# A change to a kernel

A Trainium2 kernel in Tile for eight cores. Each change is traced through the code before it is run; then its result is given, and at the end why.

## The inputs

From the reference program:

~~~python
D_MODEL = 1024
BATCH = 1
SEQ = 1024
DEPTH = 1
D_ATTN = D_MODEL // 2
HEAD_DIM_A = 64
N_HEADS_A = D_ATTN // HEAD_DIM_A
DILATED_BRANCHES = ((128, 1), (512, 4), (2048, 16))
BAND_BLOCK = 128
D_MLSTM = D_MODEL // 2
N_HEADS_M = 4
HEAD_DIM_M = D_MLSTM // N_HEADS_M
CONV_WIDTH = 4
MLSTM_CHUNK = 128
D_MIX = D_ATTN + D_MLSTM
PROJ_WIDTHS = (D_ATTN, D_ATTN, D_ATTN, D_MLSTM, D_MLSTM, D_MLSTM, N_HEADS_M, N_HEADS_M)
N_EXPERTS = 32
TOP_K = 4
D_EXPERT = D_MODEL
SWIGLU_LIMIT = 7.0
SWIGLU_ALPHA = 1.702
MOE_BLOCK = 128
DEEPNORM_ALPHA = (2 * DEPTH) ** 0.25
DEEPNORM_BETA = (8 * DEPTH) ** -0.25
LN_EPS = 1e-5
RMS_EPS = 1e-6
kernel_name = "hymba_dilated_mlstm_moe_deepnorm"
~~~

The reference program's inputs, by name, type and shape, before any split over the cores:

~~~text
x: bfloat16 [1, 1024, 1024]
w_in: bfloat16 [1, 1024, 3080]
conv_w: bfloat16 [1, 4, 512]
conv_b: bfloat16 [1, 512]
w_mq: bfloat16 [1, 4, 128, 128]
w_mk: bfloat16 [1, 4, 128, 128]
b_igate: bfloat16 [1, 4]
b_fgate: bfloat16 [1, 4]
mnorm_g: bfloat16 [1, 512]
w_out: bfloat16 [1, 1024, 1024]
ln1_g: bfloat16 [1, 1024]
ln1_b: bfloat16 [1, 1024]
w_router: bfloat16 [1, 1024, 32]
b_router: bfloat16 [1, 32]
w_gate: bfloat16 [1, 32, 1024, 1024]
b_gate: bfloat16 [1, 32, 1024]
w_up: bfloat16 [1, 32, 1024, 1024]
b_up: bfloat16 [1, 32, 1024]
w_down: bfloat16 [1, 32, 1024, 1024]
b_down: bfloat16 [1, 32, 1024]
ln2_g: bfloat16 [1, 1024]
ln2_b: bfloat16 [1, 1024]
~~~

## The kernel

This version passes the check below. Parts that the changes do not touch are left out, as marked.

~~~python
import numpy as np
import concourse.bass as bass
from concourse import mybir
from concourse.replica_groups import PhysicalAddress, get_dma_mask_from_physical, logical_to_physical_core_id
BF = mybir.dt.bfloat16
F32 = mybir.dt.float32
U32 = mybir.dt.uint32
I32 = mybir.dt.int32
CAP = 256
SYNC = mybir.DependencyInfo(mybir.DependencyClass.Sync, mybir.DependencyReason.SCHED_ONLY)
ALU = mybir.AluOpType
ACT = mybir.ActivationFunctionType
# ... lines 13 to 67 left out
def kernel(tc, ins, outs):
# ... lines 69 to 83 left out
    with tc.sbuf_pool(name="wpool", bufs=4) as wpool, tc.sbuf_pool(name="keep", bufs=1) as keep, tc.sbuf_pool(name="b16", bufs=2) as b16p:
# ... lines 85 to 94 left out
        idb = idt[:]
# ... lines 96 to 171 left out
        for o, nm, k in ((0, "b_gate", 32), (32, "b_up", 32), (64, "b_down", 32), (96, "mnorm_g", 4), (100, "ln1_g", 8), (108, "ln1_b", 8),
                         (116, "conv_w", 4), (120, "conv_b", 1)):
            src = ins[nm][0]
# ... lines 175 to 192 left out
        def xpose(t):
            p = ps(BF, [128, 8, 128])
            for d in range(8):
                nc.tensor.transpose(p[:, d, :], xs[:, t, 128 * d:128 * d + 128], idb)
# ... lines 197 to 210 left out
        nc.tensor.transpose(pcol[:], rows[:], idb)
# ... lines 212 to 230 left out
        def score(o, q, k, mask, first):
            nc.tensor.matmul(o, idb, mask, start=first, stop=False, skip_group_check=True)
# ... lines 233 to 266 left out
        mm_ = tc.manual_schedule(engines={mybir.EngineType.PE, mybir.EngineType.DVE, mybir.EngineType.Activation})
# ... lines 268 to 275 left out
        for w in range(4):
            nc.vector.tensor_scalar(dg[:, w, :], idb, cols[:, 116 + w:117 + w], None, ALU.mult)
# ... lines 278 to 280 left out
        for tl, nm in ((g1, "ln1_g"), (b1, "ln1_b")):
            nc.sync.dma_start(out=tl[:], in_=ins[nm][0].partition_broadcast(128))
        wts = {}
        def load_w(i, pool, parts=((0, 4), (4, 8))):
            e, nm = i // 3, ("w_gate", "w_up", "w_down")[i % 3]
            if (e, nm) not in wts:
                wts[e, nm] = pool.tile([128, 8, 1024], BF, name="wt", tag="b16" if pool is b16p else "wt")
            return [nc.sync.dma_start(out=wts[e, nm][:, a:b, :], in_=ins[nm][0, e, 128 * a:128 * b, :].rearrange("(k p) c -> p k c", p=128))
# ... lines 289 to 301 left out
        nc.vector.tensor_tensor(sel, idb[0:48, 0:16], idb[0:48, 16:32], ALU.add)
        nc.vector.tensor_tensor(sel, sel, idb[0:48, 32:48], ALU.add)
# ... lines 304 to 309 left out
        def gates_lf(pg):
            nc.vector.tensor_scalar(gi, pg[:, :, bass.ds(hd, 1)].squeeze(2), bigf[:, 0:1], None, ALU.add)
            nc.vector.tensor_scalar(gf, pg[:, :, bass.ds(hd + 4, 1)].squeeze(2), bigf[:, 1:2], None, ALU.add)
# ... lines 313 to 317 left out
            nc.vector.tensor_tensor_scan(lfp[:, 1:8], lf[:, 0:7], zer[:].to_broadcast([128, 7]), 0.0, ALU.add, ALU.add)
# ... lines 319 to 329 left out
        def gates_rows():
            p = ps()
            nc.tensor.matmul(p[0:48, 0:128], T3, idb, start=True, stop=True)
# ... lines 333 to 340 left out
        def conv(h):
# ... lines 342 to 349 left out
            nc.vector.scalar_tensor_tensor(xcT[:, hs], pc[:], cols[:, 120:121], sg[:], ALU.add, ALU.mult)
# ... lines 351 to 358 left out
        def vtok_a():
            p1 = ps(BF, [128, 8, 128])
            for t in range(8):
                nc.tensor.transpose(p1[:, t, :], vT[:, 128 * t:128 * t + 128], idb)
            nc.scalar.copy(va[:, 0, :, 0:64], p1[:, :, 0:64])
            return p1
        def vtok_b():
            p2 = ps(BF, [128, 2, 8, 64])
            for r in range(4):
                for b in range(2):
                    nc.tensor.transpose(p2[:, 0, 2 * r + b, :], vT[0:64, bass.ds(r + 512 * b, 128, step=4)], idb[0:64, 0:64])
            for b in range(8):
                nc.tensor.transpose(p2[:, 1, b, :], vT[0:64, bass.ds(b, 128, step=8)], idb[0:64, 0:64])
# ... lines 372 to 395 left out
        def bpost2(hh):
            for h in (hh,):
                Xh = s2p.tile([128, 4, 128], F32, name="X", tag="s2")
                Rh = s2p.tile([128, 4, 128], F32, name="R", tag="s2")
                for c in range(4):
                    nc.vector.scalar_tensor_tensor(Xh[:, c, :], mTf, bj[:, 4 * h + c:4 * h + c + 1], Bb[:, 4 * h + c, :], ALU.add, ALU.subtract)
# ... lines 402 to 418 left out
        def maxrow(h):
            p = ps()
            for b in range(4):
                nc.tensor.matmul(p[0:1, 128 * b:128 * b + 128], mtb[:, 4 * h + b:4 * h + b + 1], idb, start=b == 0, stop=b == 3, skip_group_check=True)
# ... lines 423 to 456 left out
        def S(g):
            cur, tot = groups[g]
            p = ps()
            for (kk, qq, mm, vt, outsl, n), off in cur:
                score(p[:, off:off + n], kk, qq, mm, off == 0)
# ... lines 462 to 464 left out
        def PV(g):
            cur, pt = groups[g]
            for (kk, qq, mm, vt, outsl, n), off in cur:
# ... lines 468 to 521 left out
        def state(h):
# ... lines 523 to 525 left out
            for c in range(4 * h, min(7, 4 * h + 4)):
                if c == 0:
                    nc.vector.tensor_copy(C[:, 1, :], p[:, 0, :])
                else:
                    nc.vector.scalar_tensor_tensor(C[:, c + 1, :], C[:, c, :], dcol[:, c:c + 1], p[:, c % 4, :], ALU.mult, ALU.add)
# ... lines 531 to 547 left out
        def router_pe():
# ... lines 549 to 552 left out
            nc.vector.tensor_tensor(cbr[:], pgb[:, 32:64], brt[:], ALU.add)
# ... lines 554 to 576 left out
        mm_ = tc.manual_schedule(engines={mybir.EngineType.PE, mybir.EngineType.DVE, mybir.EngineType.Activation, mybir.EngineType.Pool})
# ... lines 578 to 655 left out
        def busy(n, src):
            for i in range(n):
                nc.tensor.matmul(warm[:], idb, src, start=True, stop=True, skip_group_check=True)
        mm_ = tc.manual_schedule(engines={mybir.EngineType.PE})
# ... lines 660 to 671 left out
        mm_ = tc.manual_schedule(engines={mybir.EngineType.PE, mybir.EngineType.DVE, mybir.EngineType.Activation})
# ... lines 673 to 684 left out
        for dma in zeros + load_w(4, b16p, ((2, 5),)):
            tc.add_manual_dep(dma.ins, sqis[0].ins.name, SYNC, reason="the exchange of the features goes first")
# ... lines 687 to 705 left out
        def resid(h):
            hs = slice(512 * h, 512 * h + 512)
            nc.vector.scalar_tensor_tensor(z[:, hs], xo[:, hs], ALPHA, pys[h][:], ALU.mult, ALU.add)
        def ztr(h):
            pt_ = ps(F32, [128, 4, 128])
            for d in range(4):
                nc.tensor.transpose(pt_[:, d, :], z[:, 512 * h + 128 * d:512 * h + 128 * d + 128], idf)
            nc.scalar.copy(hT[:, 4 * h:4 * h + 4], pt_[:])
        pl = ps(F32, [128, 32])
        def router(h):
            for d in range(4 * h, 4 * h + 4):
                nc.tensor.matmul(pl[:], hT[:, d, :], gwr[:, d, :], start=d == 0, stop=d == 7)
        wout(0, 0)
        wout(1, 0)
        wout(0, 1)
        resid(0)
        nc.vector.bn_stats(st1[:, 0, :], z[:, 0:512])
        wout(1, 1)
        ztr(0)
        resid(1)
        nc.vector.bn_stats(st1[:, 1, :], z[:, 512:1024])
        ztr(1)
        router(0)
        router(1)
        mv1 = mx_.tile([128, 2], F32, name="mv1")
        nc.vector.bn_aggr(mv1[:], st1[:].rearrange("p a b -> p (a b)"))
        rstd1 = mx_.tile([128, 1], F32, name="rstd1")
        nc.scalar.activation(rstd1[:], mv1[:, 1:2], ACT.Ln, bias=epsl[:])
        nc.scalar.activation(rstd1[:], rstd1[:], ACT.Exp, scale=-0.5)
        nmu = mx_.tile([128, 1], F32, name="nmu")
        nc.vector.tensor_scalar(nmu[:], mv1[:, 0:1], -1.0, None, ALU.mult)
        zg1 = hres
        lg = mx_.tile([128, 32], F32, name="lg")
        v8 = mx_.tile([128, 8], F32, name="v8")
        H = [slice(512 * h, 512 * h + 512) for h in range(2)]
        nc.vector.scalar_tensor_tensor(zg1[:, H[0]], z[:, H[0]], mv1[:, 0:1], g1[:, H[0]], ALU.subtract, ALU.mult)
        nc.vector.scalar_tensor_tensor(hb[:, H[0]], zg1[:, H[0]], rstd1[:], b1[:, H[0]], ALU.mult, ALU.add)
        nc.vector.scalar_tensor_tensor(lg[:], cg[:], nmu[:], pl[:], ALU.mult, ALU.add)
        nc.vector.scalar_tensor_tensor(lg[:], lg[:], rstd1[:], cbr[:], ALU.mult, ALU.add)
        nc.vector.max(v8[:], lg[:])
        nm = mx_.tile([128, 1], F32, name="nm")
        nc.vector.tensor_scalar(nm[:], v8[:, 0:1], -1.0, None, ALU.mult)
        ex = mx_.tile([128, 32], F32, name="ex")
        last_exp = nc.scalar.activation(ex[:], lg[:], ACT.Exp, bias=nm[:])
        nc.scalar.preload_act_table_set("sigmoid_and_others")
        nc.vector.scalar_tensor_tensor(zg1[:, H[1]], z[:, H[1]], mv1[:, 0:1], g1[:, H[1]], ALU.subtract, ALU.mult)
        gsum = mx_.tile([128, 1], F32, name="gsum")
        nc.vector.scalar_tensor_tensor(gts[:], lg[:], v8[:, 3:4], ex[:], ALU.is_ge, ALU.mult, accum_out=gsum[:])
        nc.vector.reciprocal(gsum[:], gsum[:])
        last_g = nc.vector.tensor_scalar(gts[:], gts[:], gsum[:], None, ALU.mult)
        nc.vector.scalar_tensor_tensor(hb[:, H[1]], zg1[:, H[1]], rstd1[:], b1[:, H[1]], ALU.mult, ALU.add)
        nc.vector.scalar_tensor_tensor(hres[:], zg1[:], rstd1[:], b1[:], ALU.mult, ALU.add)
        mm_.__exit__(None, None, None)
        dump("gts", gts[:])
        dump("h", hres[:])
        nc.gpsimd.tensor_copy(V[:], vals)
        s2c.__exit__(None, None, None)
        ptp.__exit__(None, None, None)
        f4c.__exit__(None, None, None)
        b2c.__exit__(None, None, None)
        mix.__exit__(None, None, None)
        poc.__exit__(None, None, None)
        psc.__exit__(None, None, None)
        with tc.sbuf_pool(name="w2", bufs=1) as w2, tc.sbuf_pool(name="moe", bufs=1) as mo, tc.sbuf_pool(name="moe2", bufs=2) as mo2, \
                tc.sbuf_pool(name="sp", bufs=3) as sp, \
                tc.psum_pool(name="psg", bufs=2) as psg, tc.psum_pool(name="psd", bufs=4) as psd, tc.psum_pool(name="pst", bufs=2) as pst:
            NE = (mybir.EngineType.PE, mybir.EngineType.DVE, mybir.EngineType.Activation)
            bias3 = mo.tile([128, 96], F32, name="bias3")
            nc.scalar.copy(bias3[:], cols[:, 0:96])
            nc.scalar.activation(bias3[:, 32:64], cols[:, 32:64], ACT.Identity, bias=1.0)
            def wb(e):
                return lambda j, t: wts[e, ("w_gate", "w_up", "w_down")[j]][:, :, 128 * t:128 * t + 128], lambda j, t: bias3[:, 32 * j + 8 * e + t:32 * j + 8 * e + t + 1]
            gw = mo.tile([128, 8, CAP], BF, name="gw")
            uw = mo.tile([128, 8, CAP], BF, name="uw")
            sw = mo.tile([128, 8, CAP], BF, name="sw")
            yw = mo.tile([128, 8, CAP], BF, name="yw")
            for tl in (gw, uw):
                nc.scalar.mul(tl[:].rearrange("p a b -> p (a b)"), cb[:, 1024:3072], 0.0)
            xg = [mo.tile([128, 1024], BF, name=f"xg{k}") for k in range(8)]
            G4 = mo.tile([128, 8, 4], F32, name="G4")
            M4 = mo.tile([128, 8, 4], BF, name="M4")
            pos = mo.tile([128, 8, 4], F32, name="pos")
            gat = mo.tile([128, 8], F32, name="gat")
# ... lines 789 to 795 stand in the diff
                for i in range(n):
                    nc.tensor.matmul(warm2[:, 0:w], idb, cb[:, 0:w], start=True, stop=True, skip_group_check=True)
            def slots(S, pidx, e, h, k0):
                for r in range(8):
                    nc.tensor.matmul(pidx, S[:, r, 128 * h:128 * h + 128], V[:, r, e, :], start=(r == 0 and h == 0), stop=r == 7,
                                     skip_group_check=True)
                    if e < 2 and h == 0:
                        busy2(1, 192)
            def index(sx, ixo, n=2):
                nc.vector.tensor_tensor(ixo, sx[:, 0:n, 0], sx[:, 0:n, 1], ALU.add)
            def index2(sx, ixo, iso, gto, ac, n=2):
                nc.vector.tensor_tensor(gto, sx[:, 0:n, 2], sx[:, 0:n, 3], ALU.add)
                nc.vector.scalar_tensor_tensor(ac, sx[:, 0:n, 4], 1.0, slot_neg[:, 0:n], ALU.subtract, ALU.mult)
                nc.vector.tensor_tensor(iso, ac, ixo, ALU.add)
            with tc.collective(replica_groups=GROUPS, shared_outs=[gall[:], hall[0:1024, :]], sems=3) as cc:
                i0 = cc.remote_dma_broadcast_einops(hall[0:1024, 0:384], hb[:, 0:384], remote_sem=cc.sems[2], repeat="R p c -> S (R p) c")
                i1 = cc.remote_dma_broadcast_einops(gall[:], gts[:], remote_sem=cc.sems[0], repeat="R p c -> S p R c")
                i2 = cc.remote_dma_broadcast_einops(hall[0:1024, 384:1024], hb[:, 384:1024], remote_sem=cc.sems[1], repeat="R p c -> S (R p) c")
                cc.wait_inc(cc.sems[0], i1, acquire=[gall[:]])
                cc.wait_inc(cc.sems[2], i0, acquire=[hall[0:1024, 0:384]])
                cc.wait_inc(cc.sems[1], i2, acquire=[hall[0:1024, 384:1024]])
            man = tc.manual_schedule(engines=set(NE) | {mybir.EngineType.Pool})
            man.__enter__()
            m4 = nc.vector.tensor_scalar(M4[:], gall[:, :, bass.ds(pid * 4, 4)], 0.0, None, ALU.is_gt)
            nc.vector.tensor_copy(G4[:], gall[:, :, bass.ds(pid * 4, 4)])
            for dma in load_w(4, b16p, ((5, 8),)):
                tc.add_manual_dep(dma.ins, m4.ins.name, SYNC, reason="the exchange of h goes first")
            pp = pst.tile([128, 8, 4], F32, name="pp", tag="pst")
            nc.tensor.matmul(pp[:], tri_s, M4[:], start=True, stop=False, skip_group_check=True)
            for r in range(7):
                nc.tensor.matmul(pp[:, r + 1:8, :], ones_b, M4[:, r:r + 1, :].to_broadcast([128, 7 - r, 4]), start=False, stop=r == 6, skip_group_check=True)
            pcn = pst.tile([1, 4], F32, name="pcn", tag="pst")
            for r in range(8):
                nc.tensor.matmul(pcn[:], ones_b[:, 0:1], M4[:, r, :], start=r == 0, stop=r == 7)
            nc.vector.scalar_tensor_tensor(pos[:], pp[:], 1.0, M4[:], ALU.add, ALU.mult)
            nc.gpsimd.tensor_copy(V[:, :, :, 2], G4[:])
            nc.gpsimd.tensor_tensor(V[:, :, :, 3], G4[:], V[:, :, :, 2], ALU.subtract)
            def onehot(e, S, r0, r1, eng=nc.vector):
                for r in range(r0, r1):
                    eng.tensor_scalar(S[:, r, :], iota_c, pos[:, r, e:e + 1], None, ALU.is_equal)
            def find(e, S, sx):
                pidx = psd.tile([128, 2, 5], F32, name="pidx", tag="psd")
                for h in range(2):
                    slots(S, pidx[:, h, :], e, h, 0)
                return lambda: nc.vector.tensor_copy(sx[:], pidx[:])
            def locate(e, sx):
                sl = slice(2 * e, 2 * e + 2)
                index(sx, ix[:, sl])
                index2(sx, ix[:, sl], ixs[:, sl], gat[:, sl], acol[:, sl])
            def new_S():
                return sp.tile([128, 8, CAP], BF, name="S"), mo2.tile([128, 2, 5], F32, name="sx")
            def gather(k):
                return nc.gpsimd.indirect_dma_start(out=xg[k][:], out_offset=None, in_=hall[:, :],
# ... lines 849 to 861 stand in the diff
                        if both:
                            nc.vector.tensor_copy(o[:, 0:4], p[:, 0:4])
                            nc.scalar.copy(o[:, 4:8], p[:, 4:8])
                        else:
                            nc.vector.tensor_copy(o, p[:])
                return xgT, finish
            def gu(W3, bias, t, xgT, W, rr, pre=(), post=()):
                p = psg.tile([128, 2, CAP], F32, name="pg", tag="psg")
                for j in range(2):
                    for d in range(8):
                        nc.tensor.matmul(dyn(p[:, j, 0:W], rr, "PE"), W3(j, t)[:, d], dyn(xgT[:, d, 0:W], rr, "PE"),
                                         start=(j == 0 and d == 0), stop=d == 7, skip_group_check=True)
                g, u, s = gw[:, t, 0:W], uw[:, t, 0:W], sw[:, t, 0:W]
                for f in pre:
                    f()
                nc.vector.tensor_scalar(dyn(g, rr, "DVE"), dyn(p[:, 0, 0:W], rr, "DVE"), bias(0, t), 7.0, ALU.add, ALU.min)
                nc.scalar.activation(dyn(u, rr, "ACT"), dyn(p[:, 1, 0:W], rr, "ACT"), ACT.Identity, bias=bias(1, t))
                nc.scalar.activation(dyn(s, rr, "ACT"), dyn(g, rr, "ACT"), ACT.Sigmoid, scale=1.702)
                for f in post:
                    f()
            def pair(t0, t1, W):
                g, u, s = gw[:, t0:t1, 0:W], uw[:, t0:t1, 0:W], sw[:, t0:t1, 0:W]
                return (lambda: nc.vector.tensor_scalar(u, u, -6.0, 8.0, ALU.max, ALU.min),
                        lambda: nc.vector.tensor_tensor(u, u, g, ALU.mult),
                        lambda: nc.vector.tensor_tensor(s, s, u, ALU.mult))
            def gate_up(W3, bias, xgT, W, rr, mid=lambda t: None, last=lambda: None):
                p01, p23, p45, p6, p7 = (pair(a, b, W) for a, b in ((0, 2), (2, 4), (4, 6), (6, 7), (7, 8)))
                pre = {2: p01[:1], 4: p23[:1], 6: p45[:1], 7: p6[:1]}
                post = {2: p01[1:2], 3: p01[2:], 4: p23[1:2], 5: p23[2:], 6: p45[1:2], 7: (p45[2], p6[1])}
                for t in range(8):
                    gu(W3, bias, t, xgT, W, rr, pre.get(t, ()), post.get(t, ()))
                    mid(t)
                last()
                for f in (p7[0], p6[2], p7[1], p7[2]):
                    f()
            def dn(W3, bias, dts, W, rr):
                pd = {}
                def mm(dt, ts):
                    if dt not in pd:
                        pd[dt] = psd.tile([128, 512], F32, name="pd", tag="psd")
                    for t in ts:
                        nc.tensor.matmul(dyn(pd[dt][:, 0:W], rr, "PE"), W3(2, dt)[:, t], dyn(sw[:, t, 0:W], rr, "PE"),
                                         start=t == 0, stop=t == 7)
                def out_(dt):
                    nc.scalar.activation(dyn(yw[:, dt, 0:W], rr, "ACT"), dyn(pd[dt][:, 0:W], rr, "ACT"), ACT.Identity, bias=bias(2, dt))
                for dt in dts[:3]:
                    mm(dt, range(7))
                for dt in dts[:3]:
                    mm(dt, [7])
                    out_(dt)
                for dt in dts[3:]:
                    mm(dt, range(8))
                    out_(dt)
            def fin(e, c, blocks):
                prev = dve = mul = None
                for h, gcol, icol, ye in blocks:
                    p = pst.tile([128, 4, 128], BF, name="pf", tag="pst")
                    for d in range(4):
                        nc.tensor.transpose(p[:, d, :], yw[:, 4 * c + d, 128 * h:128 * h + 128], idb)
                    o = ye[:, 512 * c:512 * c + 512]
                    if h == 0:
                        dve = nc.vector.tensor_scalar(o, p[:].rearrange("p a b -> p (a b)"), gcol, None, ALU.mult)
                    else:
                        mul = nc.scalar.mul(o, p[:].rearrange("p a b -> p (a b)"), gcol)
                    sc = nc.gpsimd.indirect_dma_start(out=ypart[c][:, :], out_offset=bass.IndirectOffsetOnAxis(ap=icol, axis=0),
                                                      in_=o, in_offset=None, compute_op=ALU.add)
                    if prev is not None:
                        tc.declare_no_dep(sc.ins, prev.ins, reason="the two blocks of an expert hold different rows")
                    prev = sc
                return dve, mul
            def blocks(e):
                return [(h, gat[:, 2 * e + h:2 * e + h + 1], ixs[:, 2 * e + h:2 * e + h + 1], xg[2 * e + h]) for h in range(2)]
            S0 = sp.tile([128, 8, CAP], BF, name="S")
            sx0 = mo.tile([128, 2, 5], F32, name="sx0")
            onehot(0, S0, 7, 8, nc.gpsimd)
            onehot(0, S0, 0, 7)
# ... lines 938 to 943 stand in the diff
            locate(0, sx0)
            for k in range(2):
                gather(k)
            S1, sx1 = new_S()
            onehot(1, S1, 0, 8)
            find(1, S1, sx1)()
            locate(1, sx1)
            for k in range(2, 4):
                last_gather = gather(k)
            for dma in load_w(5, b16p):
                tc.add_manual_dep(dma.ins, last_gather.ins.name, SYNC, reason="the gathers go first")
            ixf = mo.tile([128, 1], U32, name="ixf")
            ixsf = mo.tile([128, 1], U32, name="ixsf")
            gatf = mo.tile([128, 1], F32, name="gatf")
            acf = mo.tile([128, 1], F32, name="acf")
            nmax = nc.values_load(cnt[:, 4:5], min_val=0, max_val=1024, skip_runtime_bounds_check_because="a count of the 1024 tokens")
            with tc.If(nmax > CAP):
                with tc.For_i(0, 24, 1) as k:
                    left = nc.values_load(rem[:].rearrange("o a b -> o (a b)")[:, bass.ds(k, 1)], min_val=-1024, max_val=1024,
                                          skip_runtime_bounds_check_because="a count of the 1024 tokens less a multiple of 128 up to 896")
                    with tc.If(left > 0):
                        e = k // 6
                        xf = xg[7]
                        for kk in range(4, 7):
                            nc.gpsimd.memset(xg[kk][:, 0:1], 0.0)
                        bd_ = mo2.tile([128, 3, 8], F32, name="bd_")
                        for j in range(3):
                            nc.vector.tensor_copy(bd_[:, j, :], bias3[:, bass.ds(e * 8 + 32 * j, 8)])
                        pd_ = mo2.tile([128, 8], F32, name="pd_")
                        nc.vector.tensor_scalar(pd_[:], pos[:, :, bass.ds(e, 1)].squeeze(2), blk128[:, bass.ds(k % 6 + 2, 1)], None, ALU.subtract)
                        Vd = mo2.tile([128, 8, 5], BF, name="Vd")
                        nc.vector.tensor_copy(Vd[:], V[:, :, bass.ds(e, 1), :].squeeze(2))
                        S = sp.tile([128, 8, CAP], BF, name="S")
                        for r in range(8):
                            nc.vector.tensor_scalar(S[:, r, 0:128], iota_c[:, 0:128], pd_[:, r:r + 1], None, ALU.is_equal)
                        pidx = psd.tile([128, 1, 5], F32, name="pidx", tag="psd")
                        for r in range(8):
                            nc.tensor.matmul(pidx[:, 0, :], S[:, r, 0:128], Vd[:, r, :], start=r == 0, stop=r == 7)
                        sx = mo2.tile([128, 2, 5], F32, name="sx")
                        nc.vector.tensor_copy(sx[:, 0:1], pidx[:])
                        index(sx, ixf[:], 1)
                        index2(sx, ixf[:], ixsf[:], gatf[:], acf[:], 1)
                        nc.gpsimd.indirect_dma_start(out=xf[:], out_offset=None, in_=hall[:, :],
                                                     in_offset=bass.IndirectOffsetOnAxis(ap=ixf[:], axis=0))
                        xt, fx = tr([xf])
                        fx()
                        def wcols(nm, t):
                            return ins[nm][0, bass.ds(e, 1), :, bass.ds(128 * t, 128)].rearrange("o (k p) c -> p (o k) c", p=128)
                        n = 128
                        with tc.For_i(0, 8, 1) as t:
                            w = w2.tile([128, 2, 8, 128], BF, name="wf", tag="wt")
                            p = psg.tile([128, 2, CAP], F32, name="pg", tag="psg")
                            for j, nm in enumerate(("w_gate", "w_up")):
                                nc.sync.dma_start(out=w[:, j], in_=wcols(nm, t), allow_slow_non_contiguous=True)
                                for d in range(8):
                                    nc.tensor.matmul(p[:, j, 0:n], w[:, j, d, :], xt[:, d, 0:n], start=(j == 0 and d == 0), stop=d == 7, skip_group_check=True)
                            g, u, sg = gw[:, 0, 0:n], uw[:, 0, 0:n], gw[:, 1, 0:n]
                            nc.vector.tensor_scalar(g, p[:, 0, 0:n], bd_[:, 0, bass.ds(t, 1)], 7.0, ALU.add, ALU.min)
                            nc.scalar.activation(u, p[:, 1, 0:n], ACT.Identity, bias=bd_[:, 1, bass.ds(t, 1)])
                            nc.scalar.activation(sg, g, ACT.Sigmoid, scale=1.702)
                            nc.vector.tensor_scalar(u, u, -6.0, 8.0, ALU.max, ALU.min)
                            nc.vector.tensor_tensor(u, u, g, ALU.mult)
                            nc.vector.tensor_tensor(sw[:, bass.ds(t, 1), 0:n].squeeze(1), sg, u, ALU.mult)
                        with tc.For_i(0, 8, 1) as t:
                            w = w2.tile([128, 8, 128], BF, name="wf", tag="wt")
                            p = psd.tile([128, 512], F32, name="pd", tag="psd")
                            nc.sync.dma_start(out=w[:], in_=wcols("w_down", t), allow_slow_non_contiguous=True)
                            for d in range(8):
                                nc.tensor.matmul(p[:, 0:n], w[:, d, :], sw[:, d, 0:n], start=d == 0, stop=d == 7)
                            nc.scalar.activation(yw[:, bass.ds(t, 1), 0:n].squeeze(1), p[:, 0:n], ACT.Identity, bias=bd_[:, 2, bass.ds(t, 1)])
                        for c in range(2):
                            fin(0, c, [(0, gatf[:], ixsf[:], xf)])
            def early():
                for dma in load_w(6, w2):
                    tc.add_manual_dep(dma.ins, last_gather.ins.name, SYNC, reason="the gathers go first")
                for tl in (sw, yw):
                    nc.gpsimd.memset(tl[:], 0.0)
                busy2(3, 512)
            def fetch(e, sx):
                locate(e, sx)
                for k in range(2 * e, 2 * e + 2):
                    gather(k)
            engs = {"PE": nc.tensor, "DVE": nc.vector, "ACT": nc.scalar}
            regs = []
            def extent(e):
                n = nc.values_load(cnt[:, e:e + 1], engines=NE, min_val=1, max_val=CAP,
                                   skip_runtime_bounds_check_because="the count is clamped to 1..CAP when it is written")
                rr = {}
# ... lines 1032 to 1041 stand in the diff
            onehot(2, S2, 0, 8)
            S3, sx3 = new_S()
            for e in range(4):
                nxt = []
                def mid(t):
                    if e and t in (1, 2):
                        fin(e - 1, t - 1, blocks(e - 1))
                    if e == 0 and t == 0:
                        find(2, S2, sx2)()
                        fetch(2, sx2)
                        onehot(3, S3, 0, 8)
                    if e == 0 and t == 2:
                        find(3, S3, sx3)()
                        fetch(3, sx3)
                    if t == 4 and e < 3:
# ... lines 1057 to 1063 stand in the diff
                if e < 3:
                    fx()
                    dn(*wb(e), range(8), CAP, regs[e])
                for i in ((7, 8, 9), (10, 11), (), ())[e]:
                    load_w(i, b16p if i == 11 else wpool)
                if e == 1:
                    for tl, nm in ((g2, "ln2_g"), (b2, "ln2_b")):
                        dma = nc.sync.dma_start(out=tl[:], in_=ins[nm][0].partition_broadcast(128))
                        tc.add_manual_dep(dma.ins, last_gather.ins.name, SYNC, reason="the gathers go first")
            man.__exit__(None, None, None)
            rsum_ = b16p.tile([128, 2, 8, 512], BF, name="rsum", tag="b16")
            oall_ = w2.tile([128, 8, 1024], BF, name="oall", tag="wt")
            rsum = [rsum_[:, c] for c in range(2)]
            zh, zl = xg[0], xg[1]
            with tc.collective(replica_groups=GROUPS, shared_outs=[rsum[0][:], rsum[1][:]], shared_ins=[ypart[0][:, :], ypart[1][:, :]], sems=2) as cc:
                incs = []
                for c in range(2):
                    dn(*wb(3), range(4 * c, 4 * c + 4), CAP, regs[3])
                    last_dve, last_mul = fin(3, c, blocks(3))
                    if c:
                        with tc.issue_after(last_mul.ins):
                            nc.scalar.preload_act_table_set("natural_log_exp_and_others")
                    incs.append(cc.remote_dma_broadcast_einops(rsum[c][:], ypart[c][0:1024, :], remote_sem=cc.sems[c],
                                                               rearrange="R (S p) c -> S p R c"))
                for c in range(2):
                    cc.wait_inc(cc.sems[c], incs[c], acquire=[rsum[c][:]], acquire_for_writing=[ypart[c][:, :]])
            with tc.issue_after(last_dve.ins):
                nc.vector.tensor_scalar(zh[:], hres[:], ALPHA, None, ALU.mult)
                dzl = nc.vector.scalar_tensor_tensor(zl[:], hres[:], ALPHA, zh[:], ALU.mult, ALU.subtract)
            with tc.issue_after(dzl.ins):
                nc.vector.memset(oall_[:], 0.0)
            st = mo.tile([128, 3, 6], F32, name="st")
            spans = [(0, 0, 512), (1, 0, 256), (1, 256, 512)]
            pzs = []
            for c, a, b in spans:
                p = psd.tile([128, 512], F32, name="pz", tag="psd")
                for i, r in enumerate((zh, zl)):
                    nc.tensor.matmul(p[:, 0:b - a], idb, r[:, 512 * c + a:512 * c + b], start=i == 0, stop=False, skip_group_check=True)
                pzs.append(p[:, 0:b - a])
            warm = psg.tile([128, 512], F32, name="warm", tag="psg")
            for r in range(3):
                nc.tensor.matmul(warm[:], idb, zl[:, 0:512], start=True, stop=True, skip_group_check=True)
            for k, (c, a, b) in enumerate(spans):
                for r in range(8):
                    nc.tensor.matmul(pzs[k], idb, rsum[c][:, r, a:b], start=False, stop=r == 7, skip_group_check=True)
                if c == 0:
                    warm = psg.tile([128, 512], F32, name="warm", tag="psg")
                    for r in range(5):
                        nc.tensor.matmul(warm[:], idb, rsum[0][:, r, :], start=True, stop=True, skip_group_check=True)
                nc.vector.bn_stats(st[:, k, :], pzs[k])
            mv = mo.tile([128, 2], F32, name="mv")
            nc.vector.bn_aggr(mv[:], st[:].rearrange("p a b -> p (a b)"))
            nmu = mo.tile([128, 1], F32, name="nmu")
            nc.vector.tensor_scalar(nmu[:], mv[:, 0:1], -1.0, None, ALU.mult)
            rstd = mo.tile([128, 1], F32, name="rstd")
            nmr = mo.tile([128, 1], F32, name="nmr")
            ob = mo.tile([128, 1024], BF, name="ob")
            with tc.manual_schedule(engines={mybir.EngineType.DVE, mybir.EngineType.Activation}):
                nc.scalar.activation(rstd[:], mv[:, 1:2], ACT.Ln, bias=epsl[:])
                nc.scalar.activation(rstd[:], rstd[:], ACT.Exp, scale=-0.5)
                nc.scalar.mul(nmr[:], nmu[:], rstd[:])
                for o in (slice(0, 256), slice(256, 512)):
                    nc.scalar.activation(ob[:, o], pzs[0][:, o], ACT.Identity, bias=nmr[:], scale=rstd[:])
                zc = hres[:, 512:1024]
                for k in (1, 2):
                    o = slice(256 * k - 256, 256 * k)
                    nc.vector.scalar_tensor_tensor(zc[:, o], pzs[k], mv[:, 0:1], g2[:, 256 * k + 256:256 * k + 512], ALU.subtract, ALU.mult)
                nc.vector.scalar_tensor_tensor(ob[:, 512:1024], zc, rstd[:], b2[:, 512:1024], ALU.mult, ALU.add)
                for o in (slice(0, 256), slice(256, 512)):
                    nc.vector.tensor_tensor(ob[:, o], ob[:, o], g2[:, o], ALU.mult)
                    nc.vector.tensor_tensor(ob[:, o], ob[:, o], b2[:, o], ALU.add)
            for cs in (slice(512, 1024), slice(0, 512)):
                nc.sync.dma_start(out=out[0, 0:128, cs], in_=ob[:, cs])
            cuts = [slice(512, 1024), slice(0, 256), slice(256, 512)]
            with tc.collective(replica_groups=GROUPS, shared_outs=[oall_[:]], sems=6) as cc:
                for arm in tc.SwitchCoreId([mybir.EngineType.Pool], n=128):
                    rank, pa, mask = _to_rank0(arm)
                    if rank == 0:
                        cc.wait_entry_barrier(synchronizes=[oall_[:]])
                    for c, cs in enumerate(cuts if rank else ()):
# ... lines 1144 to 1154 left out
~~~

## The check

Each version is built for the chip and then run in the instruction-level simulator with its race detector on. The run must end, and the outputs must be finite and agree with the reference within bounds. A version can fail by a data race, a semaphore race, a deadlock, NaN or inf, wrong values, a read of memory that it has not written, or a refusal by the build. The simulator fills memory that was never written with NaN and refuses most reads of bytes that still belong to an earlier tile. Tile gives a tile its slot at its first write; tiles of one tag take their slots in the order in which the code first writes them, while other ready work may be reordered; a deadlock over slots is found when the kernel is built. The race detector takes semaphore waits and drains, with what follows from them, as order. Queue order serves between TensorE's matmuls and transposes, except in the row-tile case below; on another engine it does not order a compute instruction's write after an earlier compute instruction's read, whatever the distance. It also counts as data races, when nothing orders them, two engines on one PSUM bank and 32-partition quadrant, reads included; two matmuls from different row tiles of one tiling mode into one bank and quadrant; and two Pool instructions in which different Q7 cores both read or both write the same 16 partitions, the cores being counted from each operand's start partition. A wait on an engine's compute instruction covers its earlier compute instructions. Most reads of SBUF or PSUM bytes last written under another tensor's name are refused, padding included.

## Change 1, to the kernel above

~~~diff
--- before.py
+++ after.py
@@ -789,7 +789,7 @@
             ix = mo.tile([128, 8], U32, name="ix")
             ixs = mo.tile([128, 8], U32, name="ixs")
             acol = mo.tile([128, 8], F32, name="acol")
-            cnt = mo.tile([1, 8], I32, name="cnt")
+            cnt = mo.tile([1, 12], I32, name="cnt")
             rem = mo.tile([1, 4, 6], I32, name="rem")
             warm2 = psg.tile([128, 512], F32, name="warm2", tag="psg")
             def busy2(n, w):
@@ -849,13 +849,16 @@
                                                     in_offset=bass.IndirectOffsetOnAxis(ap=ix[:, k:k + 1], axis=0))
             def dyn(ap, rr, eng):
                 return ap.shape_from_register(rr[eng]) if rr else ap
-            def tr(xs_, both=True):
+            def tr(xs_, both=True, rr=None):
                 xgT = mo2.tile([128, 8, CAP], BF, name="xgT")
                 evict = []
                 for h, xh in enumerate(xs_):
                     p = pst.tile([128, 8, 128], BF, name="pt", tag="pst")
                     for d in range(8):
-                        nc.tensor.transpose(p[:, d, :], xh[:, 128 * d:128 * d + 128], idb)
+                        if h and rr:
+                            nc.tensor.matmul(p[:, d, :].shape_from_register(rr), xh[:, 128 * d:128 * d + 128], idb.shape_from_register(rr), is_transpose=True)
+                        else:
+                            nc.tensor.transpose(p[:, d, :], xh[:, 128 * d:128 * d + 128], idb)
                     evict.append((xgT[:, :, 128 * h:128 * h + 128], p))
                 def finish():
                     for o, p in evict:
@@ -938,6 +941,7 @@
             take0 = find(0, S0, sx0)
             nc.vector.tensor_scalar(cnt[:, 0:4], pcn[:], 1.0, float(CAP), ALU.max, ALU.min)
             nc.vector.reduce_max(cnt[:, 4:5], pcn[:], axis=AX.X)
+            nc.vector.tensor_scalar(cnt[:, 8:12], cnt[:, 0:4], -128.0, 1.0, ALU.add, ALU.max)
             nc.vector.tensor_tensor(rem[:], pcn[:].unsqueeze(2).to_broadcast([1, 4, 6]), blk128[0:1, 2:8].unsqueeze(1).to_broadcast([1, 4, 6]), ALU.subtract)
             busy2(3, 512)
             take0()
@@ -1032,10 +1036,14 @@
                 for nm, en in engs.items():
                     rr[nm] = en.shape_register(e)
                     en.move_shape([rr[nm]], [[(1, n)]])
+                m = nc.values_load(cnt[:, 8 + e:9 + e], engines=(mybir.EngineType.PE,), min_val=1, max_val=CAP - 128,
+                                   skip_runtime_bounds_check_because="the count is clamped to 1..CAP - 128 when it is written")
+                rr["second"] = nc.tensor.shape_register(4 + e)
+                nc.tensor.move_shape([rr["second"]], [[(1, m)]])
                 regs.append(rr)
             early()
             extent(0)
-            xt, fx = tr(xg[0:2])
+            xt, fx = tr(xg[0:2], rr=regs[0]["second"])
             busy2(4, 512)
             fx()
             S2, sx2 = new_S()
@@ -1057,7 +1065,7 @@
                         extent(e + 1)
                 def last():
                     if e < 3:
-                        nxt.extend(tr(xg[2 * e + 2:2 * e + 4], both=False))
+                        nxt.extend(tr(xg[2 * e + 2:2 * e + 4], both=False, rr=regs[e + 1]["second"]))
                 gate_up(*wb(e), xt, CAP, regs[e], mid, last)
                 if nxt:
                     xt, fx = nxt
~~~

### Trace

1. The diff, in its order.
 - `cnt` grows from [1, 8] to [1, 12] I32, which is 32 bytes more per partition in pool `mo`.
 - `tr` gains `rr=None`. For `h` = 1 with a register, the eight transposes into `p[:, d, :]` (tag `pst`, PSUM) become `matmul(..., is_transpose=True)`, with output and identity both shaped by the register.
 - DVE writes `cnt[:, 8:12]` from `cnt[:, 0:4]`: add -128, then max with 1.
 - `extent(e)` loads `cnt[:, 8 + e:9 + e]` on PE, takes `shape_register(4 + e)` and sets it to (1, m).
 - The first `tr` gets `regs[0]["second"]`; the `tr` in `last()` gets `regs[e + 1]["second"]`.

2. `cnt` widening. The old tile used columns 0:4 and 4:5. The new columns 8..11 are the last four of twelve, so `cnt[:, 8 + e:9 + e]` for e = 3 is column 11, in bounds. Thirty-two bytes is small growth, and no total is needed.

3. The new DVE instruction. Who writes its input before it reads? `nc.vector.tensor_scalar(cnt[:, 0:4], pcn[:], 1.0, float(CAP), ALU.max, ALU.min)` stands two instructions above on the same engine. The Trainium skill's VectorE page warns that queue order alone does not make a same-engine read-after-write safe. Here both accesses go through one tile's tracked ranges, and Tile emits the needed wait. Values: a count of 128 gives 0, then max gives 1. A count of 150 gives 22. A count of 256 gives 128. All are small integers, exact in fp32 and in I32. The operands are SBUF, partition 0, legal for DVE. The neighbour `reduce_max` writes column 4, disjoint from 8..11.

4. The register load. Is m within its bounds? `min_val=1, max_val=CAP - 128` is 1..128, and step 3 gives exactly 1..128. The load on PE waits for the DVE write of `cnt`, which stands before `extent(0)` in the code. Registers 0..3 on PE hold n, and 4..7 hold m, so no live register is overwritten: the load for e + 1 goes to 5 + e while 4 + e has already been used. How many shape registers the engine offers is not printed.

5. Is `regs[e + 1]` there when `last()` runs? `extent(0)` appends entry 0 before the first `tr`. Within expert e, `mid(4)` runs `extent(e + 1)` and `last()` comes after t = 7. For e = 0 that makes `regs[1]` present, for e = 2 `regs[3]`; e = 3 skips both. No index error.

6. Operand roles in the new matmul. The stationary operand is `xh[:, 128 * d:128 * d + 128]`, 128 tokens by 128 features. The moving operand is `idb`, 128 by m. Output is feature rows by token columns: column j of the output is token j of the second block, for j in 0..m-1. The data direction agrees with `nc.tensor.transpose`. Output and input are both BF. Does the matmul span all partitions? Yes, K = 128 and M = 128; only the free count is cut.

7. Odd m. The Trainium skill's PSUM page says that a 2-byte transpose writes two slots as one 4-byte word, and a last slot without a partner is paired with zero. For m = 1, column 0 gets data and column 1 gets zero. For m = 21, column 21 gets zero. For m = 127, column 127 gets zero. Each `p[:, d, :]` starts at byte 256·d, 4-byte aligned, so the spill stays in its own 256-byte run. No overwrite of the next d.

8. Which bytes of `p` are written now? `p` is `pst.tile([128, 8, 128], BF, name="pt", tag="pst")`, 8·128·2 = 2048 bytes, one full bank. Before the change, each d wrote 256 bytes and eight of them covered the bank. Now for h = 1 each d writes 2·m bytes, rounded up to a word. With m = 1: 4 bytes at offset 0, 4 at 256, ..., 4 at 1792, for a total of 32 of 2048. With m = 22: 44 bytes at each of eight offsets, 352 of 2048. Only m of 127 or 128 covers the bank.

9. Which bytes are read? `evict.append((xgT[:, :, 128 * h:128 * h + 128], p))` and `finish` are unchanged. For the first call `both` is True, giving `nc.vector.tensor_copy(o[:, 0:4], p[:, 0:4])` and `nc.scalar.copy(o[:, 4:8], p[:, 4:8])`. For later calls it is `nc.vector.tensor_copy(o, p[:])`. None of these takes a shape register; all 128 columns of every d are read. For h = 1, columns past the written part are read without any write under this `pt`.

10. Could something else have filled those bytes under this name? A search of the printed lines for a memset of `p` finds none. The contrast is in SBUF: `gw` and `uw` are zeroed by `nc.scalar.mul(..., 0.0)`, `sw` and `yw` by `nc.gpsimd.memset`, and the reads of the unshaped `pair` steps rest on those of `gw`, `uw` and `sw`. `pt` has no such line. Outside the fallback, earlier holders of the two `pst` slots are `pp` ([128, 8, 4] F32, 128 bytes) and `pcn` (16 bytes on partition 0), both of other names; later ones are `pf` and the `pt` of the other blocks, again other tiles. Before `psg`/`psd`/`pst` opened, the banks belonged to pools now closed. Whatever lies in columns m..127 is either never written or another tile's.

11. Does the data let m reach 127 everywhere? There are 1024 tokens with 4 picks each, 4096 picks over 32 experts, a mean of 128. Coverage needs a count of at least 255, which at most 16 experts can have (17·255 = 4335 exceeds 4096). Each of the eight cores calls `tr` for its four experts, 32 calls in all. At least 16 of those calls leave part of the second bank unwritten, for any routing.

12. Is the stale part consumed further on? `gu` reads `dyn(xgT[:, d, 0:W], rr, "PE")`, n columns. For n > 128, m = n - 128, so columns up to 128 + m - 1 are all real. For n ≤ 128 the second half is not read. Results would be right if the copy were let through; the refused read is the copy itself, which comes earlier.

13. Ordering of the rest. The transposes and the copies still share `pt`, so the cross-engine wait remains, and the two eviction engines: the DVE copy of `p[:, 0:4]` and the ScalarE copy of `p[:, 4:8]` keep the order that the tile's bank tracking imposes. The fallback `tr([xf])` has only h = 0 and `rr=None`, so it keeps full transposes.

14. Weighing. The counts, registers, indices and the odd-m word close. The eviction of the second block reads full 128 columns from a bank in which only m are written, and step 11 makes that certain on every schedule. It would be met at `fx()` after `extent(0)`, or at a later expert's. A builder objection to the register-shaped transpose is possible but no printed line supports it; NaN reaching a check first is the lesser alternative. The forecast is a refused read of unwritten or foreign PSUM bytes.

Verdict before the run: it reads memory that it has not written, or goes out of bounds (chance of passing: 6 in 100).

### Result

The version read memory that it had not written, or went out of bounds.

~~~text
concourse.bass_interp.WorkerFailure: Worker process crashed during simulation: 1 (exit code 1), 3 (exit code 1), 4 (exit code 1), 5 (exit code 1), 6 (exit code 1), 7 (exit code 1), 8 (exit code 1)
Worker 1 raised RuntimeError: Attempt to read data for psum tensor pt_1513 (id: 85) accessed memory that's potentially conflicting with
- po1_394 (line 426, id: 17)
- pcn_1199 (line 827, id: 75)
(The other workers' errors are in this exception's `raised`, and on stderr.)
~~~

## Trying a fix

Steps 8 and 9 found it: `finish` reads all 128 columns where m are written. `pt_1513` is likely the second block's bank, which `pcn_1199` held before and `po1_394` earlier still. The copies must stop at m, as the transposes do, which needs the register on DVE too.

~~~diff
--- before.py
+++ after.py
@@ -857,11 +857,14 @@
                     for d in range(8):
                         if h and rr:
-                            nc.tensor.matmul(p[:, d, :].shape_from_register(rr), xh[:, 128 * d:128 * d + 128], idb.shape_from_register(rr), is_transpose=True)
+                            nc.tensor.matmul(dyn(p[:, d, :], rr, "PE"), xh[:, 128 * d:128 * d + 128], dyn(idb, rr, "PE"), is_transpose=True)
                         else:
                             nc.tensor.transpose(p[:, d, :], xh[:, 128 * d:128 * d + 128], idb)
                     evict.append((xgT[:, :, 128 * h:128 * h + 128], p))
                 def finish():
-                    for o, p in evict:
-                        if both:
+                    for h, (o, p) in enumerate(evict):
+                        if h and rr:
+                            for d in range(8):
+                                nc.vector.tensor_scalar(dyn(o[:, d, :], rr, "DVE"), dyn(p[:, d, :], rr, "DVE"), 1.0, None, ALU.mult)
+                        elif both:
                             nc.vector.tensor_copy(o[:, 0:4], p[:, 0:4])
                             nc.scalar.copy(o[:, 4:8], p[:, 4:8])
@@ -1037,8 +1040,9 @@
                     rr[nm] = en.shape_register(e)
                     en.move_shape([rr[nm]], [[(1, n)]])
-                m = nc.values_load(cnt[:, 8 + e:9 + e], engines=(mybir.EngineType.PE,), min_val=1, max_val=CAP - 128,
+                m = nc.values_load(cnt[:, 8 + e:9 + e], engines=(mybir.EngineType.PE, mybir.EngineType.DVE), min_val=1, max_val=CAP - 128,
                                    skip_runtime_bounds_check_because="the count is clamped to 1..CAP - 128 when it is written")
-                rr["second"] = nc.tensor.shape_register(4 + e)
-                nc.tensor.move_shape([rr["second"]], [[(1, m)]])
+                rr["second"] = {nm: engs[nm].shape_register(4 + e) for nm in ("PE", "DVE")}
+                for nm in ("PE", "DVE"):
+                    engs[nm].move_shape([rr["second"][nm]], [[(1, m)]])
                 regs.append(rr)
             early()
~~~

Each of eight DVE copies now reads the m columns its transpose wrote, and `gu` reads only n columns of `xgT`: up to 128 + m when n exceeds 128, else none of the second half. A product with 1.0 keeps bf16 values. No tile grows. The risks are DVE's supply of shape registers 4 to 7 and of ordinary registers, and a hidden fault over m of 1 or odd m. Passing is likelier than not. Chance of passing: 77 in 100.

The patched version passed the check.

The run confirms that ending the second block's copies at m cures the fault in the simulator; the patched version was not run on a chip. The transposes stay cut to m. Given up are ScalarE's share of that block in the first `tr` and, in the later ones, the single wide DVE copy of it. The printed lines show no other place to mend, and no run tested a hunk alone.

## Why change 1 failed

The stated check decides it: most reads of bytes last written under another tensor's name are refused, these copies' among them, whether or not their values are used later. Before the change the eight full transposes wrote every byte of `pt`, so the full evictions were covered.

Only the checker objects. The stale columns land in `xgT` from 128 + m on (from 128 + m + 1 for odd m, after the paired zero), and `dyn(xgT[:, d, 0:W], rr, "PE")` reads n columns: 128 + m when n is above 128, at most 128 otherwise. The failing version was not run on a chip.

The trace in hindsight. Steps 8 to 10 decided it. Step 14 placed the refusal at the first `fx()` or at a later expert's; the slot order makes the first likely.

Step 10 is false in "Whatever lies in columns m..127 is either never written or another tile's": for odd m, column m holds the paired zero, as step 7 says. Foreign bytes then start at column m + 1. Step 14 makes the same slip in "only m are written".

The result settles the doubt in step 14 about a builder objection, since the simulation started. Step 4 left the number of shape registers open; the build accepted indices up to 4 + 3 = 7 on PE, and for the patched version on DVE too. The message does not say why worker 2 is absent from its list.

To carry over. When a write into a tile is cut short, by a register-held count or otherwise, check that every later read of that tile stays within the bytes written, or that something filled the rest under that tile's name, even if the extra columns are never used.
